# A change to a kernel

A Trainium2 kernel in raw Bass. Each change is traced through the code before it is run; then its result is given, and at the end why.

## The inputs

From the reference program:

~~~python
D_MODEL = 1024
BATCH = 1
SEQ = 512
DEPTH = 2
BLOCK_Q = 128
EPS = 1e-6
NEG_INF = -1e30
ROPE_THETA = 10000.0
MLA_HEADS = 8
MLA_Q_RANK = 256
MLA_KV_RANK = 128
MLA_NOPE = 64
MLA_ROPE = 32
MLA_QK = MLA_NOPE + MLA_ROPE
MLA_V = 64
SB_HEADS = 8
SB_DIM = 64
SB_WIDTH = SB_HEADS * SB_DIM
FOX_HEADS = 16
FOX_DIM = 64
FOX_WIDTH = FOX_HEADS * FOX_DIM
D_FF = ((8 * D_MODEL // 3 + 255) // 256) * 256
EVEN_IN = MLA_Q_RANK + MLA_KV_RANK + MLA_ROPE + 3 * SB_WIDTH
EVEN_OUT = MLA_HEADS * MLA_V + SB_WIDTH
ODD_IN = 3 * FOX_WIDTH + FOX_HEADS
ODD_OUT = FOX_WIDTH
DEPTH_2 = 1
N_MEM = 256
MLSTM_HEADS = 4
MLSTM_HEAD_DIM = D_MODEL // MLSTM_HEADS
MLSTM_DIM = MLSTM_HEADS * MLSTM_HEAD_DIM
MLSTM_CHUNK = 128
CONV_WIDTH = 4
SGU_GROUPS = 8
SGU_GROUP_DIM = D_MODEL // SGU_GROUPS
SGU_DIM = SGU_GROUPS * SGU_GROUP_DIM
SGU_CHUNK = 128
N_BRANCH = 2
IN_WIDTHS = (2 * MLSTM_DIM, MLSTM_DIM, MLSTM_DIM, MLSTM_HEADS, MLSTM_HEADS, SGU_DIM, SGU_DIM, N_BRANCH * D_MODEL)
def setup_inputs(seed=0):
    out = dict(first_inputs(seed))
    for name, value in second_inputs(seed + 1).items():
        if name != "x":
            out[name + "_2"] = value
    return out
def setup_inputs(seed=0):
    import zlib
    import numpy as np
    out = dict(_drawn_inputs(seed))
    spreads = {}
    factors = {'l0_mla_q_a_norm': 3.482,
     'l0_mla_q_norm': 2.677,
     'l0_mla_k_norm': 2.927,
     'norm_mix_g_2': 4.083,
     'b_gate_2': 8.0,
     'conv_b_2': 35.214,
     'mh_norm_g_2': 8.0,
     'sgu_norm_g_2': 5.923,
     'b_s_2': 5.2,
     'norm_x_g_2': 8.0,
     'norm_mem_g_2': 8.0,
     'norm_moe_g_2': 3.078,
     'b_rg_2': 29.988,
     'b_re_2': 19.912,
     'norm_f_g_2': 7.947}
    for name, (base, spread) in spreads.items():
        noise = np.random.default_rng([zlib.crc32(name.encode()), seed]).standard_normal(out[name].shape)
        drawn = base * np.exp(spread * noise) if base else spread * noise
        out[name] = __import__('jax').numpy.asarray(drawn.astype(out[name].dtype))
    for name, factor in factors.items():
        out[name] = (out[name] * factor).astype(out[name].dtype)
    return out
~~~

## The kernel

This version passes the check below. Parts that the changes do not touch are left out, as marked.

~~~python
from contextlib import ExitStack
import numpy as np
import concourse.bass as bass
from concourse import mybir
F32 = mybir.dt.float32
I32 = mybir.dt.int32
F32R = mybir.dt.float32r
U32 = mybir.dt.uint32
ALU = mybir.AluOpType
ACT = mybir.ActivationFunctionType
AX = mybir.AxisListType.X
P = 128
S = 512
NT = S // P
D = 1024
KD = D // P
# ... lines 17 to 20 left out
SLOT = 4096
NS = 3
PIECE = 2048
# ... lines 24 to 34 left out
FT = FF // P
FC = FF // 256
FH = 16
# ... lines 38 to 48 left out
class Pair:
    def __init__(self, high, low):
        self.h, self.l, self.high_f = high, low, high.bitcast(F32)
    def __getitem__(self, at):
        return Pair(self.h[at], self.l[at])
class Chain:
    def __init__(self, eng, sem):
        self.eng, self.sem, self.n = eng, sem, 0
    def mark(self, ins):
        self.n += 1
        ins.then_inc(self.sem, 1)
# ... lines 60 to 68 left out
def kernel_body(nc, I, out):
# ... lines 70 to 74 left out
    def sem(name):
        return ctx.enter_context(nc.semaphore(name))
    with ctx:
        xT = sb("xT", [P, KD, S])
        def sb_twice(name, shape):
            plain = sb(name, shape)
            at = nc.sbuf_base - 4 * int(np.prod(shape[1:]))
            return plain, nc.alloc_sbuf_tensor_at(name + "_parts", shape, F32R, offset=at)
        actT, actR = sb_twice("actT", [P, KD, S])
        orow = actT[:, :, :].rearrange("p (t a) s -> p t (a s)", t=NT)
        ident = sb("ident", [P, P])
        tri = sb("tri", [P, P])
        ones = sb("ones", [P, P])
        maskz = sb("maskz", [P, S])
        rank1 = sb("rank1", [P, P])
        gains = sb("gains", [P, 64])
        cols2 = sb("cols2", [P, 96])
# ... lines 92 to 96 left out
        rs = sb("rs", [P, 8])
        mx = sb("mx", [P, 8])
        bi = sb("bi", [P, 8])
        rinv = sb("rinv", [P, 8])
# ... lines 101 to 108 left out
        CS = sb("CS", [P, NT, FH])
# ... lines 110 to 116 left out
        def area(base, off, *shape, dt=F32):
            n = int(np.prod(shape))
            assert base + off + n <= free, (off, n, free - base)
            at = (base + off, n, dt == F32R)
# ... lines 121 to 129 left out
        def work(off, *shape):
            return area(NS * SLOT, off, *shape)
# ... lines 132 to 137 left out
        ps = ctx.enter_context(nc.psum_tensor("ps", [P, NBANK, BANK], F32))
        G_A0, G_F0, G_A1, G_F1, G_MIX, G_X, G_MEM, G_MOE = range(8)
        norm_names = ["l0_attn_norm", "l0_ffn_norm", "l1_attn_norm", "l1_ffn_norm",
                      "norm_mix_g_2", "norm_x_g_2", "norm_mem_g_2", "norm_moe_g_2"]
        CW, CB, QA, BS, FQ, FK, GQ, GK = 0, 64, 80, 83, 91, 92, 93, 94
        w_full = [sem(f"w_full{i}") for i in range(NS)]
# ... lines 144 to 158 left out
        vch, ach, pch = sem("vch"), sem("ach"), sem("pch")
        cst = sem("cst")
        x_at = [sem(f"x_at{t}") for t in range(NT)]
        c_id, c_gn, c_row, c_ang, c_sin = (sem(n) for n in ("c_id", "c_gn", "c_row", "c_ang", "c_sin"))
        w_hi, w_lo = sem("w_hi"), sem("w_lo")
        pu = sem("pu")
# ... lines 165 to 170 stand in the diff
        f_ab, f_ln, f_sum, f_cum, f_ct = (sem(n) for n in ("f_ab", "f_ln", "f_sum", "f_cum", "f_ct"))
        i_in, i_ct = sem("i_in"), sem("i_ct")
        q_hs, q_rd, q_rt, q_hn = (sem(n) for n in ("q_hs", "q_rd", "q_rt", "q_hn"))
        q_vs, q_vr, q_vn, q_wt, q_wm, q_mix = (sem(n) for n in ("q_vs", "q_vr", "q_vn", "q_wt", "q_wm", "q_mix"))
        q_ms, q_mr, q_dg, q_mt, q_mh = (sem(n) for n in ("q_ms", "q_mr", "q_dg", "q_mt", "q_mh"))
        l_ws, l_me = sem("l_ws"), sem("l_me")
# ... lines 177 to 188 left out
        counts = {}
        def use(s, n):
            b = counts.get(s.name, 0)
            counts[s.name] = b + n
            return b
        stages = []
        def stage(pe=None, act=None, dve=None, po=None, meet=True):
            stages.append((pe, act, dve, po, meet))
        chunks = []
        loads_at = [0] * NS
        pieces = []
        def kpc(w):
            return w.rearrange("(k p) c -> p k c", p=P)
        class Weights:
            def __init__(self, loads, kt, n, runs, last=True):
# ... lines 204 to 218 left out
            def product(self, pe, operands, dst, free, need=None, mid=None):
                for i, (k0, k1) in enumerate(self.cuts):
                    pe.wait_ge(w_lo, self.at + i + 1)
# ... lines 222 to 239 left out
        def high(eng, p):
            raw, full, w, _ = pieces[p]
            eng.wait_ge(*full)
            if p >= 2:
                eng.wait_ge(*pieces[p - 2][3])
            if eng is nc.vector:
                eng.tensor_copy(w.h, raw).then_inc(w_hi, 1)
            else:
                eng.activation(w.h, raw, ACT.Copy).then_inc(w_hi, 1)
        def low(dve, p):
            raw, _, w, _ = pieces[p]
            dve.wait_ge(w_hi, p + 1)
            dve.tensor_tensor(w.l, raw, w.high_f, ALU.subtract).then_inc(w_lo, 1)
        class Split:
            def __init__(self, jobs, after=None):
                self.w = [job.w for job in jobs]
                self.started = after is not None
                if after:
                    after.w.append(self.w[0])
            def pieces(self, j, lo, hi):
# ... lines 260 to 265 left out
            def before(self, eng, j):
                self.do(eng, self.pieces(j + 1, 0, 1))
            def after(self, eng, j):
                self.do(eng, self.pieces(j + 1, 1, 99))
# ... lines 270 to 283 left out
        class Groups:
            def __init__(self, n, who):
                self.who = [who[g % len(who)] for g in range(n)]
                sems = {"A": ea, "V": ev, "C": midv}
                base = {k: use(s, self.who.count(k)) for k, s in sems.items()}
                base["X"], sems["X"] = 0, None
                self.freed, self.held = [], []
                for g, k in enumerate(self.who):
                    base[k] += 1
                    self.freed.append((sems[k], base[k]))
                    self.held.append(holder.get(g % NBANK))
                    holder[g % NBANK] = (self, g)
            def bank(self, g):
                return g % NBANK
            def wait_free(self, eng, g):
                if self.held[g]:
                    other, at = self.held[g]
# ... lines 301 to 308 left out
        class Norm:
            def __init__(self, gain, added, row=True):
                self.gain, self.added, self.row = gain, added, row
                self.sq0, self.hi0, self.ac0, self.lo0 = use(n_sq, KD), use(n_hi, KD), use(n_ac, KD - 1), use(n_lo, KD)
                self.st0 = use(n_col, 1)
                self.row0 = use(n_dg, 1) if row else None
                self.freed = (n_rxb, self.row0 + 1) if row else (n_var, self.st0 + 1)
            def g(self, k):
                return gains[:, 8 * self.gain + k:8 * self.gain + k + 1]
            def chunk_act(self, act, k):
                act.wait_ge(*self.added[k])
                if k > 1:
                    act.wait_ge(n_ac, self.ac0 + k - 1)
                act.activation(sq_row if k else acc_row, xT[:, k, :], ACT.Square).then_inc(n_sq, 1)
                act.activation(low_x.h[:, k, :], xT[:, k, :], ACT.Copy, scale=self.g(k)).then_inc(n_hi, 1)
            def chunk_dve(self, dve, k):
                if k:
                    dve.wait_ge(n_sq, self.sq0 + k + 1)
                    if k > 1:
                        dve.wait_ge(n_ac, self.ac0 + k - 1)
                    dve.tensor_tensor(acc_row, acc_row, sq_row, ALU.add).then_inc(n_ac, 1)
                dve.wait_ge(n_hi, self.hi0 + k + 1)
                dve.scalar_tensor_tensor(out=low_x.l[:, k, :], in0=xT[:, k, :], scalar=self.g(k),
                                         in1=low_x.high_f[:, k, :], op0=ALU.mult, op1=ALU.subtract).then_inc(n_lo, 1)
            def need(self, pe):
                return lambda k: pe.wait_ge(n_lo, self.lo0 + k + 1)
# ... lines 335 to 363 left out
        def norm_stage(src, dst, gain, tiles, buf, early=None):
# ... lines 365 to 371 left out
            gr = Groups(2 * tiles, "V")
# ... lines 373 to 376 left out
            def act(act, ch):
                for t in range(tiles):
                    if t:
                        act.wait_ge(ssd, ss0 + t)
                    act.activation(junk, src[:, t, :], ACT.Square, accum_out=r[:, t:t + 1]).then_inc(ssd, 1)
                for t in range(tiles):
                    act.wait_ge(rsd, rs0 + t + 1)
                    act.activation(diag[:, t, :], ident[:, :], ACT.Copy, scale=r[:, t:t + 1]).then_inc(xsd, 1)
                for g in range(2 * tiles):
                    act.wait_ge(ev, gr.freed[g][1])
                    act.activation(dst[place(g)].h, tmp[:, g % 4], ACT.Copy).then_inc(ea, 1)
# ... lines 388 to 426 left out
        class Rows:
            def __init__(self, gr, g0, lhs, tiles, loads, n, kt=KD, blocks=1, more=False, past=False):
                self.gr, self.g0, self.lhs, self.tiles, self.n, self.blocks, self.past = (
                    gr, g0, lhs, tiles, n, blocks, past)
                self.w = Weights(loads, kt, n * blocks, tiles * blocks, last=not more)
# ... lines 432 to 434 left out
            def pe(self, pe, need=None, mid=None):
                self.w.product(pe, self.operands, self.src,
                               None if self.past else lambda r: self.gr.wait_free(pe, self.g0 + r), need, mid)
            def ready(self, eng, r):
                eng.wait_ge(mm, self.w.m0 + r + 1)
            def src(self, r):
                return ps[:, self.gr.bank(self.g0 + r), 0:self.n]
        class Cols(Rows):
            def __init__(self, gr, g0, rhs, n, loads, cols=(0, 128, 256, 384), kt=KD, more=False, past=False):
                self.gr, self.g0, self.rhs, self.n, self.tiles, self.past, self.cols = gr, g0, rhs, n, 4, past, cols
                self.w = Weights(loads, kt, 512, 4, last=not more)
            def operands(self, r, w, i, k):
                return w[:, i, self.cols[r]:self.cols[r] + P], self.rhs[:, k, :]
        class Thin(Cols):
            def __init__(self, gr, g0, rhs, n, loads, kt=KD):
                self.gr, self.g0, self.rhs, self.n, self.tiles, self.past = gr, g0, rhs, n, 1, False
                self.w = Weights(loads, kt, n, 1)
                self.t0, self.c0 = use(t_tr, 1), use(t_ev, 1)
            def operands(self, r, w, i, k):
                return w[:, i, :], self.rhs[:, k, :]
            def src(self, r):
                return ps[0:self.n, self.gr.bank(self.g0), :]
# ... lines 457 to 467 left out
            def turned(self, t):
                return ps[:, self.gr.bank(self.g0 + 1), t * self.n:t * self.n + self.n]
        def take_act(act, src, dst, scale=1.0):
# ... lines 471 to 473 left out
        def plain_stage(jobs, gr, norm, norm_job, norm_g, split, meet=True):
            order = [job for job, _, _, _ in jobs]
            normed = [n for n, (_, _, _, kind) in enumerate(jobs) if kind]
            def pe(pe, ch):
                for n, job in enumerate(order):
                    if n == norm_job:
                        job.pe(pe, norm.need(pe), lambda pe: norm.sums_pe(pe, gr, norm_g))
                        norm.row_pe(pe, gr, norm_g)
                    else:
                        job.pe(pe)
            def moves(eng, who):
                split.start(eng)
                for j, (job, dst, scale, kind) in enumerate(jobs):
# ... lines 487 to 489 left out
                    if j == norm_job:
                        if who == "A":
                            norm.row_act(eng, gr, norm_g)
                        norm.wait_col(eng)
                        norm.wait_row(eng)
                    for r in range(job.tiles):
                        if gr.who[job.g0 + r] == who:
                            job.ready(eng, r)
                            if kind == "row":
                                scale = rx[:, r:r + 1]
# ... lines 500 to 504 left out
                            else:
                                eng.tensor_scalar(dst(r), job.src(r), scale, None, ALU.mult).then_inc(ev, 1)
# ... lines 507 to 509 left out
        A0 = 4 * PIECE
        def residual(dve, job, r, k):
            job.ready(dve, r)
            dve.tensor_tensor(xT[:, k, :], xT[:, k, :], job.src(r), ALU.add).then_inc(ev, 1)
        def out_stage(src, wts, gain, row=True, before=None, ready=None):
            oT = parts(A0, A0 + 4096, KD, S)
            gt = Groups(8, "V")
            tr0, hi0 = use(tr, 8), use(ea, 8)
            gr = Groups(8, "V")
            jobs = [Cols(gr, 4 * c, oT, S, [(kpc(wts[:, c * 512:c * 512 + 512]), 0)]) for c in range(2)]
            split = Split(jobs, before)
            norm = Norm(gain, [gr.freed[k] for k in range(KD)], row)
            first = jobs[0].w.at
# ... lines 523 to 525 left out
            def oT_need(pe):
                return lambda k: pe.wait_ge(*gt.freed[4 * (k // 4) + 3])
# ... lines 528 to 539 left out
            def act(act, ch):
                for g in range(8):
# ... lines 542 to 546 left out
                    act.activation(oT[place(g)].h, ps[:, g, :].rearrange("p (k s) -> p k s", k=4),
                                   ACT.Copy).then_inc(ea, 1)
# ... lines 549 to 553 left out
            def dve(dve, ch):
                for g in range(8):
# ... lines 556 to 559 left out
                    dve.tensor_tensor(d.l, ps[:, g, :].rearrange("p (k s) -> p k s", k=4), d.high_f,
                                      ALU.subtract).then_inc(ev, 1)
                for c, job in enumerate(jobs):
                    split.before(dve, c)
                    for r in range(4):
                        k = 4 * c + r
                        residual(dve, job, r, k)
                        if k:
                            norm.chunk_dve(dve, k - 1)
                    if c:
                        norm.chunk_dve(dve, KD - 1)
# ... lines 571 to 576 stand in the diff
            sil = work(A0 + 24 * S, 4, S)
            scaled = work(A0 + 28 * S, 2, 2, S)
            gr = Groups(2 * FT + 18, "VVVV" + "XX" + "V" * (2 * FT + 12))
            NG = 4
            gr.freed[NG], gr.freed[NG + 1] = norm.freed, (None, 0)
            jobs, g = [], 0
            of_f = {}
            for c0, c1 in runs:
                for c in range(c0, c1):
                    jobs.append((Cols(gr, g, low_x, S, [(kpc(wg[:, 256 * c:256 * c + 256]), 0),
                                                        (kpc(wu[:, 256 * c:256 * c + 256]), 256)],
# ... lines 588 to 593 left out
                for h in range(2):
                    for a, b in ((k0, mid), (mid, k1)):
                        jobs.append((Cols(gr, g, gu[:, a - k0:, :], S,
                                          [(kpc(wd[a * P:b * P, h * 512:h * 512 + 512]), 0)], kt=b - a,
                                          more=b < k1, past=a > k0), "down" if b == k1 else "more", (h, a)))
                    g += 4
            split = Split([job for job, _, _ in jobs], before)
            tg0, si0, sc0 = use(xsd, FT), use(mida, FT), use(midv, FT)
            end = jobs[-1][0].g0 - 4
            after = Norm(gain, [gr.freed[end + k] for k in range(KD)], row)
            last_f = 2 * runs[1][0]
            def pe(pe, ch):
                for j, (job, kind, at) in enumerate(jobs):
                    if j == 0:
                        job.pe(pe, norm.need(pe), lambda pe: norm.sums_pe(pe, gr, NG))
                        norm.row_pe(pe, gr, NG)
                    elif kind == "up":
                        job.pe(pe)
                    else:
                        job.pe(pe, lambda k, a=at[1]: pe.wait_ge(*gr.freed[of_f[a + k] + 1]))
            def act(act, ch):
                split.start(act)
                for j, (job, kind, f0) in enumerate(jobs):
# ... lines 617 to 619 left out
                    if kind == "up":
                        for q in range(2):
                            f = f0 + q
                            act.wait_ge(xsd, tg0 + f + 1)
                            if f >= 4:
                                act.wait_ge(*gr.freed[of_f[f - 4] + 1])
                            act.activation(sil[:, f % 4, :], scaled[:, f % 2, 0, :], ACT.Silu).then_inc(mida, 1)
                        for q in range(2):
                            f = f0 + q
                            act.wait_ge(midv, sc0 + f + 1)
                            act.activation(gu[:, f - (last_f if f >= last_f else 0), :].h, sil[:, f % 4, :],
                                           ACT.Copy).then_inc(ea, 1)
# ... lines 632 to 636 left out
            def dve(dve, ch):
                split.start(dve)
                norm.sums_dve(dve, gr, NG)
                def scale(job, q, f):
                    b = gr.bank(job.g0 + 2 * q)
                    job.ready(dve, 2 * q + 1)
                    if f == 0:
                        norm.wait_row(dve)
                    if f >= 2:
                        dve.wait_ge(midv, sc0 + f - 1)
# ... lines 647 to 653 left out
                def rest(f):
                    dve.wait_ge(ea, hi0 + f + 1)
                    d = gu[:, f - (last_f if f >= last_f else 0), :]
                    dve.tensor_tensor(d.l, sil[:, f % 4, :], d.high_f, ALU.subtract).then_inc(ev, 2)
# ... lines 658 to 677 left out
        Pb = work(0, 4, 512)
        PT = work(2048, 2, 512)
        def causal(v):
# ... lines 681 to 683 left out
        def col(v, u):
            return v[:, u % 8:u % 8 + 1]
        class Attention:
            def __init__(self, units, length, scores, values, dv, dst, scale, preps=(), fox=False, mlstm=None,
# ... lines 688 to 699 left out
            def bank(self, v):
                return ps[:, self.sc_banks[v % len(self.sc_banks)], 0:self.length(v)]
            def value_at(self, u):
                return ps[:, self.vb[u % len(self.vb)], 0:self.dv]
            def turned(self, u, lo, hi):
                return ps[:, self.pt_banks[u % len(self.pt_banks)], lo:hi]
            def factors(self, v):
                return self.scale(v) if callable(self.scale) else (self.scale, -self.scale)
            def pe(self, pe, v):
                self.pe_preps(pe, v)
                self.pe_scores(pe, v)
                self.pe_turn(pe, v - 2, v)
                self.pe_values(pe, v - 3)
            def pe_preps(self, pe, v):
                for n, (at, _, blocks, _, _) in enumerate(self.preps):
                    if at == v:
                        if n:
                            pe.wait_ge(s_pre, self.pre0 + n)
                        if self.shared and v > 2:
                            pe.wait_ge(s_pe, self.pe0 + v - 2)
                        for t, b in enumerate(blocks):
                            m = pe.transpose(ps[0:b.shape[1], self.prep_bank, t * P:t * P + P], b, ident[:, :])
                        m.then_inc(s_pr, 1)
            def pe_scores(self, pe, v):
                nsc = len(self.sc_banks)
                if self.mlstm and v < self.units and v % NT == 0:
                    if v:
                        pe.wait_ge(s_mx, self.mx0 + v)
                    self.exponents(pe, v // NT).then_inc(s_pr, 1)
                if v < self.units:
                    if v >= nsc:
                        pe.wait_ge(s_ex, self.ex0 + v - nsc + 1)
                    self.scores(pe, v, self.bank(v), self.pre0).then_inc(s_sc, 1)
            def pe_turn(self, pe, u, v):
# ... lines 734 to 744 left out
            def pe_values(self, pe, u):
                if 0 <= u < self.units:
                    pe.wait_ge(s_pe, self.pe0 + u + 1)
                    if u >= len(self.vb):
                        pe.wait_ge(s_on, self.on0 + u - len(self.vb) + 1)
                    nb = self.length(u) // P
                    for j in range(nb):
                        m = pe.matmul(self.value_at(u), self.PT[:, u % 2, j * P:j * P + P], self.values(u, j),
                                      start=(j == 0), stop=(j == nb - 1))
                    m.then_inc(s_o, 1)
            def act(self, act, v):
                self.act_preps(act, v)
                self.act_copy(act, v - 2)
                self.act_exp(act, v)
            def act_preps(self, act, v):
                for n, (at, done, _, d, gain) in enumerate(self.preps):
                    if at == v:
                        act.wait_ge(s_pr, self.pr0 + n + 1)
                        if done:
                            act.wait_ge(s_sc, self.sc0 + done)
                        act.activation(d, ps[0:d.shape[0], self.prep_bank, :], ACT.Copy, scale=gain).then_inc(s_pre, 1)
            def act_copy(self, act, u):
                if 0 <= u < self.units:
                    act.wait_ge(s_pt, self.pt0 + u + 1)
                    if u >= 2:
                        act.wait_ge(s_o, self.o0 + u - 1)
                    L = self.length(u)
                    act.activation(self.PT[:, u % 2, 0:L], self.turned(u, 0, L), ACT.Copy).then_inc(s_pe, 1)
            def act_exp(self, act, v):
                if v < self.units:
                    L = self.length(v)
                    act.wait_ge(s_mx, self.mx0 + v + 1)
                    b = col(bi, v)
                    if self.mlstm:
                        e = self.E[:, v % 4, 0:L]
                        act.activation(e, e, ACT.Exp, bias=b).then_inc(s_t1, 1)
                        if v >= 8:
                            act.wait_ge(s_on, self.on0 + v - 7)
                        h, i = divmod(v, NT)
                        act.activation(col(em, v), b, ACT.Exp, bias=CS[:, i, h:h + 1]).then_inc(mida, 1)
                    else:
                        if v >= 4:
                            act.wait_ge(s_pt, self.pt0 + v - 3)
                        if v >= 8:
                            act.wait_ge(s_on, self.on0 + v - 7)
                        act.activation(self.Pb[:, v % 4, 0:L], self.bank(v), ACT.Exp, bias=b, scale=self.factors(v)[0],
                                       accum_out=col(rs, v)).then_inc(s_ex, 1)
            def dve_out(self, dve, ch, u):
                if 0 <= u < self.units:
                    h, i = divmod(u, NT)
                    dve.wait_ge(s_ex, self.ex0 + u + 1)
                    ch(dve.reciprocal(col(rinv, u), col(rs, u)))
                    dve.wait_ge(s_o, self.o0 + u + 1)
                    dve.tensor_scalar(self.dst(h, i), self.value_at(u), col(rinv, u), None, ALU.mult).then_inc(s_on, 1)
            def dve(self, dve, ch, v):
                units, mlstm, length = self.units, self.mlstm, self.length
                last = 4 <= v < units + 4 and len(self.vb) > 1
                if v < units:
                    L = length(v)
                    h, i = divmod(v, NT)
                    m1, b, bank = col(mx, v), col(bi, v), self.bank(v)
                    if mlstm:
                        dve.wait_ge(s_pr, self.pr0 + h + 1)
                        if v >= 4:
                            dve.wait_ge(s_pt, self.pt0 + v - 3)
# ... lines 810 to 813 left out
                        dve.tensor_scalar(b, m1, 0.0, -1.0, ALU.max, ALU.mult).then_inc(s_mx, 1)
                    else:
                        dve.wait_ge(s_sc, self.sc0 + v + 1)
# ... lines 817 to 822 left out
                if mlstm and 1 <= v <= units:
                    u = v - 1
                    L = length(u)
                    dve.wait_ge(s_sc, self.sc0 + u + 1)
                    dve.wait_ge(s_t1, self.t10 + u + 1)
                    dve.tensor_tensor_reduce(self.Pb[:, u % 4, 0:L], self.bank(u), self.E[:, u % 4, 0:L],
                                             DH ** -0.5, 0.0, ALU.mult, ALU.add, col(rs, u)).then_inc(s_ex, 1)
                if last:
                    u = v - 4
                    r, q = col(rinv, u), col(rs, u)
                    dve.wait_ge(s_ex, self.ex0 + u + 1)
# ... lines 834 to 839 left out
                if v < units and not mlstm:
                    h, i = divmod(v, NT)
                    m1, b = col(mx, v), col(bi, v)
                    ch.wait(at_max)
                if last:
                    u = v - 4
                    h, i = divmod(u, NT)
                    ch.wait(at_sum)
                    dve.wait_ge(s_o, self.o0 + u + 1)
                    dve.tensor_scalar(self.dst(h, i), self.value_at(u), col(rinv, u), None, ALU.mult).then_inc(s_on, 1)
                if v < units and not mlstm:
                    h, i = divmod(v, NT)
# ... lines 852 to 857 stand in the diff
                for v in range(units + 3):
                    a.pe(pe, v)
            def act(act, ch):
                for v in range(units + 2):
                    a.act(act, v)
            def dve(dve, ch):
                for v in range(units + 4):
                    a.dve(dve, ch, v)
            stage(pe, act, dve)
# ... lines 867 to 935 left out
        class Sums:
            def __init__(self, n, gr, g):
                self.n, self.gr, self.g = n, gr, g
                self.f, self.a = FG[:, 0, :, 0:n], FG[:, 1, :, 0:n]
                self.ab0, self.ln0, self.sum0, self.cum0 = use(f_ab, 1), use(f_ln, 1), use(f_sum, 1), use(f_cum, 1)
# ... lines 941 to 944 left out
            def log_act(self, act, ch):
                act.wait_ge(f_ab, self.ab0 + 1)
                ch(act.activation(self.a, self.a, ACT.Exp, scale=-1.0))
                act.activation(self.a, self.a, ACT.Ln, bias=1.0).then_inc(f_ln, 1)
# ... lines 949 to 965 left out
        if on(1):
# ... lines 967 to 984 left out
            gc = Groups(1, "V")
            gx = Groups(8, "V" * 8)
# ... lines 987 to 1000 left out
            def heads(v):
# ... lines 1002 to 1041 left out
            def l0_act(act, ch):
# ... lines 1043 to 1059 left out
                for j in range(3):
                    act.wait_ge(tr, tr0 + j + 1)
                    act.activation(cqT[:, j, :].h, ps[:, gr0.bank(RT + j), :], ACT.Copy,
                                   scale=cols2[:, QA + j:QA + j + 1]).then_inc(h_hi, 1)
# ... lines 1064 to 1072 left out
                for r in range(0, 8, 2):
                    up_kv.ready(act, r)
                    src, k, v = kv_views(r)
                    scale = ss[:, 4 + r // 2:5 + r // 2]
# ... lines 1077 to 1106 left out
            def l0_dve(dve, ch):
# ... lines 1108 to 1173 left out
                for r in range(1, 8, 2):
                    up_kv.ready(dve, r)
                    src, k, v = kv_views(r)
                    scale = ss[:, 4 + r // 2:5 + r // 2]
# ... lines 1178 to 1220 left out
            preps = []
# ... lines 1222 to 1276 left out
            def sb_copy(act, u):
                if 0 <= u < U0:
                    L = causal(u)
# ... lines 1280 to 1282 left out
                    act.activation(PT2[:, u % 2, 0:L], ps[:, 5, 0:L], ACT.Copy).then_inc(b_pe, 1)
            def sb_scan(dve, ch, u):
                if 0 <= u < U0:
                    L = causal(u)
# ... lines 1287 to 1291 left out
            def sb_less(dve, ch, u, scanned):
                if 0 <= u < U0:
                    p = Pb2[:, u % 4, 0:causal(u)]
                    ch.wait(scanned)
                    dve.tensor_tensor(p, sb_bank(u), p, ALU.subtract).then_inc(b_w, 1)
# ... lines 1297 to 1302 left out
            def sb_out(dve, u):
                if 0 <= u < U0:
                    h, i = divmod(u, NT)
                    dve.wait_ge(b_o, u + 1)
                    dve.tensor_copy(orow[:, i, 512 + h * 64:512 + h * 64 + 64], sb_value(u)).then_inc(b_on, 1)
# ... lines 1308 to 1332 left out
            def two_act(act, ch):
                act.preload_act_table_set("natural_log_exp_and_others")
                for v in range(U0 + 4):
# ... lines 1336 to 1346 left out
                    if v < U0:
                        ch.wait(taken)
                        ch(act.activation(t1, t1, ACT.Exp, scale=-1.0))
                        act.activation(t1, t1, ACT.Ln, bias=1.0).then_inc(b_t1, 1)
# ... lines 1351 to 1361 left out
            norm, split = out_stage(orow, I["l0_w_o"], G_F0)
        late = []
        def load_now(name, dst, src):
            s = sem(name)
            late.append((len(stages), dst, src, s))
            return s, 16
        zeroed = sem("zeroed")
        nothing = maskz[:, 0:256].rearrange("p (o c) -> p o c", o=1).to_broadcast([P, 4, 256])
        FIRST_ZERO = 10
        blocks_to_zero = []
        if on(7):
            blocks_to_zero = [(xs, n) for n in range(NE + NOVER)] + [(obuf, n) for n in range(NE, NE + NOVER)]
        if on(2):
# ... lines 1375 to 1382 stand in the diff
            sqf = work(A0 + 14464, 2, 512)
            w = I["l1_w_in"]
            NG = 4
            gr = Groups(31, "AAAA" + "XX" + "AAAA" + "VVVV" + "A" * 8 + "V" + "AV" * 4)
            gr.freed[NG], gr.freed[NG + 1] = norm.freed, (None, 0)
            fsum = Sums(FH, gr, 22)
            def fox_rows(g, j):
                return (Rows(gr, g, low_x, NT, [(kpc(w[:, j * 512:j * 512 + 512]), 0)], 512), (FQr, FKr)[j // 2], j)
            qk_jobs = [fox_rows(0, 0), fox_rows(6, 1)]
            fj = Thin(gr, 10, low_x, FH, [(kpc(w[:, 3 * D:3 * D + FH]), 0)])
            gr.freed[10], gr.freed[11] = (t_ev, fj.c0 + 1), gr.freed[13]
            forget = rxb[0:FH, :]
            qk_jobs += [fox_rows(14, 2), fox_rows(18, 3)]
            v_jobs = [(Rows(gr, 23 + 4 * j, low_x, NT, [(kpc(w[:, (4 + j) * 512:(5 + j) * 512]), 0)], 512), j)
                      for j in range(2)]
            rows_in, norm_in = gr, norm
            fox_order = [qk_jobs[0][0], qk_jobs[1][0], fj, qk_jobs[2][0], qk_jobs[3][0], v_jobs[0][0], v_jobs[1][0]]
            at_of = (0, 1, 3, 4)
            fsp = Split(fox_order, split)
            nn = NT * FH
# ... lines 1403 to 1410 stand in the diff
                    job.pe(pe, None, (lambda pe: fj.turn_pe(pe, forget)) if job is qk_jobs[2][0] else None)
                fsum.sums_pe(pe)
                for job in fox_order[5:]:
                    job.pe(pe)
            def fp_act(act, ch):
                n = 0
                fsp.start(act)
                for job, R, j in qk_jobs:
                    fsp.before(act, at_of[j])
                    if j == 0:
                        norm_in.wait_col(act)
                    for t in range(NT):
                        job.ready(act, t)
# ... lines 1424 to 1430 stand in the diff
                    if j == 1:
                        fsp.before(act, 2)
                        fj.take_act(act, forget)
                        fsp.after(act, 2)
                    if j == 2:
                        fsum.log_act(act, ch)
                for job, c in v_jobs:
                    fsp.before(act, 5 + c)
                    for t in range(0, NT, 2):
                        job.ready(act, t)
                        take_act(act, job.src(t), FVr[:, t, c * 512:c * 512 + 512], rx[:, t:t + 1])
                    fsp.after(act, 5 + c)
            def fp_norm(eng, ch, which, R):
                eng.wait_ge(rsd, rs2 + which + 1)
                rows_in.wait_taken(eng, (9, 21)[which])
# ... lines 1446 to 1454 stand in the diff
                norm_in.sums_dve(dve, rows_in, NG)
                for n in range(16):
                    c, t = divmod(n, NT)
                    if t == 0:
                        fsp.before(dve, at_of[c])
                    dve.wait_ge(ssd, sq0 + n + 1)
                    dve.tensor_reduce(st4[:, c, t, :], sqf[:, n % 2, :].rearrange("p (h c) -> p h c", c=64), AX,
                                      ALU.add).then_inc(midv, 1)
                    if t == NT - 1:
                        fsp.after(dve, at_of[c])
                    if n == 7:
# ... lines 1466 to 1469 left out
                        for t in range(NT):
                            dve.scalar_tensor_tensor(out=FG[:, 0, t, :], in0=fj.turned(t), scalar=rx[:, t:t + 1],
# ... lines 1472 to 1476 left out
                for job, c in v_jobs:
                    fsp.before(dve, 5 + c)
                    if c == 0:
                        fsum.take_dve(dve)
                    else:
# ... lines 1482 to 1489 stand in the diff
                                          ALU.mult).then_inc(ev, 1)
                    fsp.after(dve, 5 + c)
# ... lines 1492 to 1498 stand in the diff
                    ch(po.tensor_scalar(s_, s_, 1.0 / 64, EPS, ALU.mult, ALU.add))
                    po.tensor_tensor(s_, s_, nhalf[:, :].to_broadcast([P, nn]), ALU.pow).then_inc(rsd, 1)
                    fp_norm(po, ch, which, R)
            stage(fp_pe, fp_act, fp_dve, fp_po)
            preps = []
# ... lines 1504 to 1519 stand in the diff
        if on(5):
            mqk = work(A0, 16, S)
            mv = work(A0 + 8192, NT, D)
            H = work(A0 + 12288, NT, D)
            acc = work(A0 + 12288, 2, 512)
            taken = work(A0 + 13312, 2, 512)
            CTm = work(A0 + 16384, S)
            w = I["w_in_2"][0]
            NG = 4
            gr = Groups(32, "CCCC" + "XX" + "CCCC" + "VVVV" + "C" * 8 + "VX" + "AV" * 4)
            gr.freed[NG], gr.freed[NG + 1] = norm.freed, (None, 0)
# ... lines 1531 to 1559 left out
            def mp_act(act, ch):
                msp.start(act)
                for c in range(16):
# ... lines 1563 to 1568 left out
                    act.activation(mqk[:, c, :], acc[:, c % 2, :], ACT.Silu,
                                   bias=cols2[:, CB + c:CB + c + 1]).then_inc(mida, 1)
# ... lines 1571 to 1579 left out
                for c, job in enumerate(vj):
                    msp.before(act, 5 + c)
                    if c:
                        act.wait_ge(i_ct, 1)
                        act.activation(CTm[0:LH, :], ps[0:LH, rows_mix.bank(23), :], ACT.Copy).then_inc(i_ct, 1)
# ... lines 1585 to 1588 left out
            def mp_dve(dve, ch):
                msp.start(dve)
                norm_mix.sums_dve(dve, rows_mix, NG)
                for c in range(16):
# ... lines 1593 to 1605 left out
                    for s in (1, 2, 3):
                        ins = dve.scalar_tensor_tensor(out=a[:, s:S], in0=p[:, 0:S - s], scalar=tap(3 - s),
# ... lines 1608 to 1737 left out
            def mg_act(act, ch):
# ... lines 1739 to 1742 left out
                for j, (job, (_, kind, half, _)) in enumerate(zip(gj, spec)):
                    gsp.before(act, j)
                    if j == OG:
                        gr2.wait_taken(act, 7)
                        act.wait_ge(q_rd, 1)
                        for t in range(NT):
                            act.activation(sqm[:, t, :], Vs[:, t, :], ACT.Square,
                                           accum_out=ss[:, t:t + 1]).then_inc(q_vs, 1)
                    if j == UG + 1:
                        act.wait_ge(l_me, 16)
                        act.wait_ge(q_mix, G8)
                        for t in range(MT):
                            act.activation(mem_junk[:, t, :], memr[:, t, :], ACT.Square,
                                           accum_out=ss[:, 4 + t:5 + t]).then_inc(q_ms, 1)
# ... lines 1757 to 1788 left out
            def mg_dve(dve, ch):
# ... lines 1790 to 1794 left out
                def finish(n, j, t):
# ... lines 1796 to 1798 left out
                    ins = dve.tensor_tensor(d, d, tmp[:, n % 3, :], ALU.mult)
                    if j >= GB:
                        ch(ins)
                        y = H[:, t, half * 512:half * 512 + 512]
                        ins = dve.tensor_tensor(y, y, d, ALU.add)
                    ins.then_inc(xsd, 1)
                n = 0
                for j, (job, (_, kind, half, bcol)) in enumerate(zip(gj, spec)):
# ... lines 1807 to 1834 left out
                    if j == GB + 1:
                        for k in range(KD):
                            dve.wait_ge(q_mh, k - k % 2 + 2)
                            d = memT[:, k, :]
                            ins = dve.scalar_tensor_tensor(
# ... lines 1840 to 1911 left out
        if on(7):
            NR, NPB = 5, 4
# ... lines 1914 to 2545 left out
~~~

## The check

Each version is built for the chip and then run in the instruction-level simulator with its race detector on. The run must end, and the outputs must be finite and agree with the reference within bounds. A version can fail by a data race, a semaphore race, a deadlock, NaN or inf, wrong values, a read of memory that it has not written, or a refusal by the build. The simulator fills memory that was never written with NaN and refuses most reads of bytes that still belong to an earlier tile. The race detector takes semaphore waits and drains, with what follows from them, as order. Queue order serves between TensorE's matmuls and transposes, except in the row-tile case below; on another engine it does not order a compute instruction's write after an earlier compute instruction's read, whatever the distance. It also counts as data races, when nothing orders them, two engines on one PSUM bank and 32-partition quadrant, reads included; two matmuls from different row tiles of one tiling mode into one bank and quadrant; and two Pool instructions in which different Q7 cores both read or both write the same 16 partitions, the cores being counted from each operand's start partition. A wait on an engine's compute instruction covers its earlier compute instructions. Most reads of SBUF or PSUM bytes last written under another tensor's name are refused, padding included.

## Change 1, to the kernel above

~~~diff
--- before.py
+++ after.py
@@ -165,6 +165,7 @@
         s_sc, s_mx, s_ex = sem("s_sc"), sem("s_mx"), sem("s_ex")
         s_pt, s_pe = sem("s_pt"), sem("s_pe")
         s_o, s_on = sem("s_o"), sem("s_on")
+        s_nm, s_oh, s_ol = sem("s_nm"), sem("s_oh"), sem("s_ol")
         s_pr, s_pre = sem("s_pr"), sem("s_pre")
         s_t1, s_sp, s_m1, s_w, s_m2 = sem("s_t1"), sem("s_sp"), sem("s_m1"), sem("s_w"), sem("s_m2")
         out_s = sem("out_s")
@@ -571,6 +572,36 @@
                     split.after(dve, c)
             stage(pe, act, dve, None, False)
             return norm, split
+        def product_stage(oT, need, first, wts, gain, row=True):
+            gr = Groups(8, "V")
+            jobs = [Cols(gr, 4 * c, oT, S, [(kpc(wts[:, c * 512:c * 512 + 512]), 0)]) for c in range(2)]
+            split = Split(jobs)
+            norm = Norm(gain, [gr.freed[k] for k in range(KD)], row)
+            first.append(jobs[0].w.at)
+            def pe(pe, ch):
+                for c, job in enumerate(jobs):
+                    job.pe(pe, None if c else need(pe))
+            def act(act, ch):
+                high(act, first[0] + 1)
+                for c in range(2):
+                    split.before(act, c)
+                    for r in range(4):
+                        norm.chunk_act(act, 4 * c + r)
+                    split.after(act, c)
+            def dve(dve, ch):
+                low(dve, first[0] + 1)
+                for c, job in enumerate(jobs):
+                    split.before(dve, c)
+                    for r in range(4):
+                        k = 4 * c + r
+                        residual(dve, job, r, k)
+                        if k:
+                            norm.chunk_dve(dve, k - 1)
+                    if c:
+                        norm.chunk_dve(dve, KD - 1)
+                    split.after(dve, c)
+            stage(pe, act, dve, None, False)
+            return norm, split
         def ffn(norm, before, wg, wu, wd, gain, row=True):
             runs = ((0, 6), (6, 11))
             gu = parts(A0, A0 + 12 * S, 12, S)
@@ -852,6 +883,85 @@
                     if v >= 8:
                         dve.wait_ge(s_ex, self.ex0 + v - 7)
                     dve.tensor_scalar(b, m1, self.factors(v)[1], None, ALU.mult).then_inc(s_mx, 1)
+        class Columns(Attention):
+            def __init__(self, *what, pair_values, oT, first, **more):
+                super().__init__(*what, **more)
+                self.pair_values, self.oT, self.first = pair_values, oT, first
+                heads = self.units // NT
+                self.nm0, self.oh0, self.ol0 = use(s_nm, self.units), use(s_oh, heads), use(s_ol, heads)
+            def half(self, h):
+                return slice(64 * (h % 2), 64 * (h % 2) + 64)
+            def gathered(self, h):
+                return ps[self.half(h), self.vb[h % 2], :]
+            def pe(self, pe):
+                for v in range(self.units + 4):
+                    self.pe_preps(pe, v)
+                    self.pe_scores(pe, v)
+                    self.pe_turn(pe, v - 3)
+                    self.pe_values(pe, v - 4)
+            def pe_turn(self, pe, u):
+                if 0 <= u < self.units:
+                    pe.wait_ge(s_nm, self.nm0 + u + 1)
+                    if u >= 2:
+                        pe.wait_ge(s_pe, self.pe0 + u - 1)
+                    for j in range(self.length(u) // P):
+                        m = pe.transpose(self.turned(u, j * P, j * P + P), self.Pb[:, u % 4, j * P:j * P + P],
+                                         ident[:, :])
+                    m.then_inc(s_pt, 1)
+            def pe_values(self, pe, u):
+                if 0 <= u < self.units:
+                    h, i = divmod(u, NT)
+                    pe.wait_ge(s_pe, self.pe0 + u + 1)
+                    if i == 0 and h >= 2:
+                        pe.wait_ge(s_ol, self.ol0 + h - 1)
+                    for j in range(i + 1):
+                        m = pe.matmul(ps[:, self.vb[h % 2], i * P:i * P + P], self.pair_values(h, j),
+                                      self.PT[:, u % 2, j * P:j * P + P], start=(j == 0), stop=(j == i))
+                    m.then_inc(s_o, 1)
+            def need(self, pe):
+                return lambda k: pe.wait_ge(s_ol, self.ol0 + 2 * k + 2)
+            def act(self, act):
+                for v in range(self.units + 5):
+                    self.act_preps(act, v)
+                    self.act_copy(act, v - 3)
+                    if v < self.units:
+                        L = self.length(v)
+                        act.wait_ge(s_mx, self.mx0 + v + 1)
+                        if v >= 4:
+                            act.wait_ge(s_pt, self.pt0 + v - 3)
+                        if v >= 8:
+                            act.wait_ge(s_nm, self.nm0 + v - 7)
+                        act.activation(self.Pb[:, v % 4, 0:L], self.bank(v), ACT.Exp, bias=col(bi, v),
+                                       scale=self.factors(v)[0], accum_out=col(rs, v)).then_inc(s_ex, 1)
+                    if v == 9:
+                        high(act, self.first[0])
+                    h, i = divmod(v - 8, NT)
+                    if v >= 8 and i == 0:
+                        act.wait_ge(s_o, self.o0 + NT * h + NT)
+                        act.activation(self.oT.h[self.half(h), h // 2, :], self.gathered(h), ACT.Copy).then_inc(s_oh, 1)
+            def dve(self, dve, ch):
+                for v in range(self.units + 6):
+                    if v < self.units:
+                        m1, b, bank = col(mx, v), col(bi, v), self.bank(v)
+                        dve.wait_ge(s_sc, self.sc0 + v + 1)
+                        ch(dve.tensor_tensor_reduce(bank, bank, maskz[:, S - self.length(v):S], 1.0, -3e38,
+                                                    ALU.add, ALU.max, m1))
+                        if v >= 8:
+                            dve.wait_ge(s_ex, self.ex0 + v - 7)
+                        dve.tensor_scalar(b, m1, self.factors(v)[1], None, ALU.mult).then_inc(s_mx, 1)
+                    if 0 <= v - 1 < self.units:
+                        u = v - 1
+                        p = self.Pb[:, u % 4, 0:self.length(u)]
+                        dve.wait_ge(s_ex, self.ex0 + u + 1)
+                        ch(dve.reciprocal(col(rinv, u), col(rs, u)))
+                        dve.tensor_scalar(p, p, col(rinv, u), None, ALU.mult).then_inc(s_nm, 1)
+                    if v == 11:
+                        low(dve, self.first[0])
+                    h, i = divmod(v - 9, NT)
+                    if v >= 9 and i == 0:
+                        dve.wait_ge(s_oh, self.oh0 + h + 1)
+                        d = self.oT[self.half(h), h // 2, :]
+                        dve.tensor_tensor(d.l, self.gathered(h), d.high_f, ALU.subtract).then_inc(s_ol, 1)
         def attention(units, *what, **more):
             a = Attention(units, *what, **more)
             def pe(pe, ch):
@@ -1375,8 +1485,11 @@
             norm, split = ffn(norm, split, I["l0_w_gate"], I["l0_w_up"], I["l0_w_down"], G_A1, False)
         if on(3):
             FW = 65
-            FQr = work(A0, NT * FH, FW)
-            FKr = work(A0 + 4160, NT * FH, FW)
+            PAIR = 4 * NT * FW
+            fox_qk = work(A0, KD * PAIR).rearrange("p (a w b t c) -> p a w b t c", a=KD, w=2, b=2, t=NT)
+            FQr, FKr = fox_qk[:, :, 0], fox_qk[:, :, 1]
+            oT_all = area(NS * SLOT, A0, KD * PAIR, dt=F32R).rearrange("p (a c) -> p a c", a=KD)
+            oT = Pair(oT_all[:, :, 0:S], oT_all[:, :, S:2 * S])
             FVr = work(A0 + 8320, NT, D)
             FQT = work(A0 + 12416, 2, 512)
             FKT = work(A0 + 13440, 2, 512)
@@ -1403,8 +1516,7 @@
             sq0, mv2, rs2 = use(ssd, 16), use(midv, 16), use(rsd, 2)
             st4 = st[:, :].rearrange("p (c t a) -> p c t a", c=4, t=NT)
             def head_rows(R, t, j):
-                h0 = t * FH + 8 * (j % 2)
-                return R[:, h0:h0 + 8, 0:64]
+                return R[:, 4 * (j % 2):4 * (j % 2) + 4, :, t, 0:64]
             def fp_pe(pe, ch):
                 fox_order[0].pe(pe, norm_in.need(pe), lambda pe: norm_in.sums_pe(pe, rows_in, NG))
                 for job in fox_order[1:5]:
@@ -1424,7 +1536,7 @@
                         if n >= 2:
                             act.wait_ge(midv, mv2 + n - 1)
                         act.activation(sqf[:, n % 2, :], job.src(t), ACT.Square, scale=rx[:, t:t + 1]).then_inc(ssd, 1)
-                        act.activation(head_rows(R, t, j), job.src(t).rearrange("p (h c) -> p h c", c=64),
+                        act.activation(head_rows(R, t, j), job.src(t).rearrange("p (a b c) -> p a b c", b=2, c=64),
                                        ACT.Copy, scale=rx[:, t:t + 1]).then_inc(ea, 1)
                         n += 1
                     fsp.after(act, at_of[j])
@@ -1446,9 +1558,8 @@
                 for c in range(2):
                     for t in range(NT):
                         r = head_rows(R, t, c)
-                        ch.mark(eng.tensor_tensor(r, r, st4[:, 2 * which + c, t, :].rearrange("p (a o) -> p a o", o=1
-                                                                                              ).to_broadcast([P, 8, 64]),
-                                                  ALU.mult))
+                        ch.mark(eng.tensor_tensor(r, r, st4[:, 2 * which + c, t, :].rearrange(
+                            "p (a b o) -> p a b o", b=2, o=1).to_broadcast([P, 4, 2, 64]), ALU.mult))
                 ch.wait()
             def fp_dve(dve, ch):
                 fsp.start(dve)
@@ -1482,8 +1593,8 @@
                         rows_in.wait_taken(dve, 22)
                         rows_in.wait_taken(dve, 21)
                         dve.wait_ge(rsd, rs2 + 2)
-                        ch.mark(dve.tensor_scalar(FKr[:, :, 64:65].rearrange("p n o -> p (n o)"),
-                                                  CS[:, :, :].rearrange("p t h -> p (t h)"), 8.0, None, ALU.mult))
+                        ch.mark(dve.tensor_scalar(FKr[:, :, :, :, 64], CS[:, :, :].rearrange("p t (a b) -> p a b t", b=2),
+                                                  8.0, None, ALU.mult))
                     for t in range(1, NT, 2):
                         job.ready(dve, t)
                         dve.tensor_scalar(FVr[:, t, c * 512:c * 512 + 512], job.src(t), rx[:, t:t + 1], None,
@@ -1492,7 +1603,7 @@
             def fp_po(po, ch):
                 norm_in.root_po(po)
                 rows_in.wait_taken(po, 3)
-                ch.mark(po.memset(FQr[:, :, 64:65], 1.0))
+                ch.mark(po.memset(FQr[:, :, :, :, 64], 1.0))
                 for which, R in enumerate((FQr, FKr)):
                     s_ = st[:, which * nn:(which + 1) * nn]
                     po.wait_ge(midv, mv2 + 8 * (which + 1))
@@ -1504,16 +1615,19 @@
             for h in range(FH):
                 for n, (R, to, g) in enumerate(((FQr, FQT, FQ), (FKr, FKT, FK))):
                     preps.append((max(0, 4 * h - 3 + n), max(0, 4 * (h - 1)),
-                                  [R[:, t * FH + h, :] for t in range(NT)], to[0:FW, h % 2, :], cols2[0:FW, g:g + 1]))
+                                  [R[:, h // 2, h % 2, t, :] for t in range(NT)], to[0:FW, h % 2, :],
+                                  cols2[0:FW, g:g + 1]))
             def sc_fox(pe, v, b, pre0):
                 h, i = divmod(v, NT)
                 pe.wait_ge(s_pre, pre0 + 2 * h + 2)
                 return pe.matmul(b, FQT[0:FW, h % 2, i * P:i * P + P],
                                  FKT[0:FW, h % 2, 0:causal(v)], start=True, stop=True)
-            attention(FH * NT, causal, sc_fox,
-                      lambda u, j: FVr[:, j, (u // NT) * 64:(u // NT) * 64 + 64], 64,
-                      lambda h, i: orow[:, i, h * 64:h * 64 + 64], 0.125, preps, fox=True)
-            norm, split = out_stage(orow, I["l1_w_o"], G_F1)
+            first, to = [], 2 * PIECE * (1 - len(pieces) % 2)
+            fox = Columns(FH * NT, causal, sc_fox, None, P, None, 0.125, preps, fox=True,
+                          buffers=(work(to, 4, 512), work(to + 2048, 2, 512)), oT=oT, first=first,
+                          pair_values=lambda h, j: FVr[:, j, (h // 2) * P:(h // 2) * P + P])
+            stage(lambda pe, ch: fox.pe(pe), lambda act, ch: fox.act(act), fox.dve, None, False)
+            norm, split = product_stage(oT, fox.need, first, I["l1_w_o"], G_F1)
         if on(4):
             norm, split = ffn(norm, split, I["l1_w_gate"], I["l1_w_up"], I["l1_w_down"], G_MIX)
         memr = work(A0 + 4096, MT, D)
~~~

### Trace

1. The hunks, in order.
   - Three semaphores: s_nm, s_oh, s_ol.
   - product_stage: out_stage without transposes. It has eight "V" groups on banks 0..7, a Split and a Norm.
   - Columns(Attention): own pe, act and dve loops. It normalises Pb before the turn, accumulates into `ps[:, self.vb[h % 2], :]`, and writes oT by halves.
   - FQr/FKr become a [8,2,2,4,65] area, and oT is an F32R name on the same bytes.
   - head_rows, the Copy activation, the norm multiply, the FKr column and the FQr memset take the new shape.
   - preps index by pair. The fox call uses Columns, with Pb/PT at `to` and meet False, then product_stage.

2. Layout. PAIR = 4*4*65 = 1040 and 8*1040 = 8320, so FVr at A0+8320 still abuts. Head h=5, t=2 sits at pair 2, b=1, offset 2080+260+130. head_rows for j=1 takes pairs 4..7, which is heads 8..15, [4,2,64] with steps 1040, 260, 1. Source columns (a b c) match. CS "p t (a b) -> p a b t" has shape [8,2,4], as has FKr[..., 64]. The multiply's broadcast factor has shape [4,2,64]. Each operand has three free dimensions and its partitions come from dim 0. SBUF-only operands go to Pool. This hunk closes on values.

3. Does oT overwrite rows still needed? Head h's h-part is written by act at v = 8+4h, after `act.wait_ge(s_o, self.o0 + NT * h + NT)`. Head 1's rows, in pair 0 with head 0, are transposed by PE at v=1 and v=2, while head 0's oT write waits for the value group issued at PE v=7. For head 14 the write is at v=64, and head 15's preps are at 57 and 58. A wait on a later PE instruction covers those transposes. The low part waits s_oh. The high part is written under the F32R name before high_f reads it, so no stale name is read.

4. Numerics. Transposed Pb is [keys, queries]. FVr[:, j, pair] as lhsT gives [128 value dims, 128 queries], and the head's own 64 partitions are kept. Blocks j=0..i match causal(u). By the Trainium skill's PSUM page, start clears bits, not data, so columns of earlier i survive in the bank. Each i group ends before the next opens.

5. Slot reuse inside Columns.
   - Exp(v) waits s_pt for v-4 and s_nm for v-8, so Pb, rs and (through s_ex) rinv are free.
   - bi waits s_ex v-7. mx is covered through s_sc, s_ex and s_mx.
   - Turn(u) waits s_nm u+1 and s_pe u-1. PT copy(u) waits s_o u-1.
   - Bank vb[h%2] is rewritten after s_ol h-1, which is head h-2's low part. ACT and DVE reads of it are ordered by s_oh.
   The reciprocal is followed through ch before the multiply.

6. Loop alignment. Turn(u) is at PE v=u+3, and DVE normalises u at v=u+1 after s_sc u+2, which PE has already issued. Values(u) at v=u+4 follow copy(u) at act v=u+3. Head h=2 values at PE v=12 need s_ol 1, given by dve at v=9. The last gathers are v=68 (act bound 69) and v=69 (dve bound 70). One prep wait is sensitive: `if self.shared and v > 2: pe.wait_ge(s_pe, self.pe0 + v - 2)` now asks for copy v-3 before turn v-3 is issued in the same trip. It would stop if fox shares its prep bank. The definition of shared is left out, so this stays open.

7. Weight pieces. With len(pieces) even, the first piece is taken to use offset 0 and `to` = 4096; when odd they swap (the placing lines are left out). Pb and PT need 3072 of the 4096 words. high(first) runs at act v=9 and low(first) at dve v=11, waiting w_hi. high(first+1) follows act's s_o 64, so the PE reads of Pb and PT have ended. `first` is filled before the bodies run.

8. product_stage without a meeting. PE waits s_ol 2k+2 per k. Scores and turned banks are free once s_pe 64 is met. Only the vb banks may still be read while k is small, so vb among the first groups' banks would race. The vb assignment is left out. From k=7 on, all sixteen low parts are done.

9. Semaphore bookkeeping. `super().__init__(*what, **more)` reserves ranges by `use`, which returns the old count and adds n to it. The inherited object has `self.on0`, read in `pe.wait_ge(s_on, self.on0 + u - len(self.vb) + 1)`. Before the change, fox incremented s_on once per unit: `dve.tensor_scalar(self.dst(h, i), ...).then_inc(s_on, 1)`, 64 times. In the passing code the later on0 values must therefore have included 64 for fox. __init__ is not altered by the diff.

10. Does Columns increment s_on anywhere? Its dve is a full override: s_mx, s_nm, s_ol and the low piece. Its act gives s_ex and s_oh, plus s_pre and s_pe through the inherited helpers. Its pe gives s_pr, s_sc, s_pt and s_o. No line gives s_on, and no printed line lowers counts["s_on"]. So 64 units appear to be reserved and never delivered. The other inherited counts are delivered: s_sc, s_mx, s_ex, s_pt, s_pe, s_o 64 each; s_pr and s_pre 32 each. s_t1 was not incremented by fox before either.

11. Who waits on s_on next? A later Attention, the mLSTM one among them. Say s_on stands at B when fox starts. The next object gets on0 = B+64 while the semaphore still holds B. Its pe_values at u = len(vb) waits for B+65. Its own dve can bring s_on only to B+len(vb), since further outputs wait on s_o, which PE has not given. In mLSTM act at v=8 likewise waits on0+1. PE stands still, DVE stands on s_o, and nothing else raises s_on. The exact reserving line is left out, but the passing count forces 64 for fox unless it depends on an argument this call changed.

12. Forecast. Slot orders, layout and arithmetic close. The shared prep bank and vb placement depend on unseen lines and are only possible faults. The missing s_on increments would hit on every schedule at the first later attention, so the likely end is a run that stops there waiting.

Verdict before the run: it deadlocks (chance of passing: 24 in 100).

### Result

The version deadlocked.

~~~text
DeadlockException: Deadlock detected!
simulate(): machine quiescent with 26 timeline(s) still parked — deadlock:
  Core 0: PE waits for DVE, DVE waits for PE.
  The program has branches, so an instruction said to be still to come may never run.
  Core 0: PE is stuck at I-7812 (Matmult, kernel.py:783): s_on (Sem151) is 34 and must be >= 97. DVE I-20976 (TensorScalarPtr, kernel.py:880) would add 1, but DVE is stuck at it; 29 more instructions would add to it.
  Core 0: DVE is stuck at I-20976 (TensorScalarPtr, kernel.py:880): s_o (Sem150) is 98 and must be >= 99. PE I-7814 (Matmult, kernel.py:783) would add 1, but comes 2 instructions after I-7812, where PE is stuck; 29 more instructions would add to it.
  Core 0: SP is stuck at I-23412 (DMACopy, kernel.py:2584): w_lo (Sem143) is 120 and must be >= 122. DVE I-21053 (TensorTensor, kernel.py:253) would add 1, but comes 56 instructions after I-20976, where
~~~

## Trying a fix

Steps 9 to 11 found it. PE's s_on target 97 is 32 + 64 + 1: 32 earlier outputs, fox's undelivered reservation, then the first wait at u=2. s_on holds 34. DVE awaits s_o 99, which PE I-7814 would give behind I-7812. Columns must return its reservation.

~~~diff
--- before.py
+++ after.py
@@ -888,4 +888,5 @@
                 super().__init__(*what, **more)
                 self.pair_values, self.oT, self.first = pair_values, oT, first
+                use(s_on, -self.units)
                 heads = self.units // NT
                 self.nm0, self.oh0, self.ol0 = use(s_nm, self.units), use(s_oh, heads), use(s_ol, heads)
~~~

Returning 64 makes the next on0 equal 32, so PE's wait at u=2 asks for 33, which DVE has already passed with 34. Columns never reads on0, and the s_o numbers show that its 64 increments arrived. The left-out reservation is likely exactly units. No space or instruction is added. The risk is a fault hidden behind the stop: a later race, a bank overlap or another count in an unprinted stage. Chance of passing: 80 in 100.

The patched version passed the check.

The run confirms that returning the count ends the stop and that nothing hidden behind it fails the check; the patched version was not run on a chip. The patch cures the fault: later waits ask for increments that really come. It adds no wait and gives up no overlap or part of the change. "Likely exactly units" was a guess at the left-out reserving line; the pass fits it. The printed code shows no other inherited count that `Columns` leaves short.

## Why change 1 failed

A range reserved with `use` must be matched by as many increments, or returned, when a later object waits on that semaphore, because that object's base counts them. `Columns` keeps the base constructor's reservation on s_on, but its own `dve` has no `.then_inc(s_on, 1)` and never calls the inherited `dve_out`, the other printed method that raises s_on. Before the change fox's own `.then_inc(s_on, 1)` kept the two equal.

`counts` is Python bookkeeping, while the waits go to the engines; the Trainium skill's "Debugging Trainium Hangs" lists unsatisfiable semaphore waits as a cause of hangs. A chip would hang too (not run).

The trace in hindsight. The forecast was right, and steps 9 to 11 decided it. With B = 32 the trace's "B+65" is the printed 97, and its limit of B plus two banks is the printed 34.

Step 9 inferred the reserving line, which is left out, from the passing code's need for it; the message and the passing run bear it out. Steps 6 and 8 rested on left-out lines for the shared prep bank and the value banks, and step 7 on the placing of pieces. The patched version keeps all three unchanged, so none fails the check. The message does not name the attention that stopped.

To carry over. When a subclass overrides the methods that raise a semaphore but keeps a base constructor that reserves its counts, compare reserved with delivered increments for every inherited semaphore, and follow the difference to the next user's first wait.
